# A change to a kernel

A Trainium2 kernel in raw Bass. Each change is traced through the code before it is run; then its result is given, and at the end why.

## The inputs

From the reference program:

~~~python
D_MODEL = 1024
BATCH = 1
SEQ = 512
DEPTH = 2
GRID_W = 64
Q_BLOCK = 128
RET_CHUNK = 128
NORM_EPS = 1e-6
DIFF_HEADS = 4
DIFF_HEAD_DIM = 64
DIFF_V_DIM = 2 * DIFF_HEAD_DIM
DIFF_WIDTH = DIFF_HEADS * DIFF_V_DIM
PARTIAL_ROT_DIM = DIFF_HEAD_DIM // 4
PARTIAL_ROPE_THETA = 500000.0
RET_HEADS = 4
RET_KEY_DIM = 128
RET_VAL_DIM = 128
RET_WIDTH = RET_HEADS * RET_VAL_DIM
RET_ROPE_THETA = 10000.0
GQA_Q_HEADS = 8
GQA_KV_HEADS = 2
GQA_GROUP = GQA_Q_HEADS // GQA_KV_HEADS
GQA_HEAD_DIM = 64
GQA_WIDTH = GQA_Q_HEADS * GQA_HEAD_DIM
AXIAL_DIM = GQA_HEAD_DIM // 2
AXIAL_ROPE_THETA = 10000.0
N_BRANCHES = 3
BRANCH_WIDTH = 512
D_FF = 4 * D_MODEL
IN_COLS = 7424
CTX_LEN = 256
D_MIX = D_MODEL
F_GROUPS = 4
F_GROUP_DIM = 64
F_WIDTH = F_GROUPS * F_GROUP_DIM
MLA_HEADS = 8
QK_NOPE_DIM = 64
QK_ROPE_DIM = 32
V_HEAD_DIM = 64
MLA_WIDTH = MLA_HEADS * V_HEAD_DIM
Q_LORA_RANK = 256
KV_LORA_RANK = 128
CONV_WIDTH = D_MIX - F_WIDTH - MLA_WIDTH
CONV_KERNEL = 31
N_MOD = 6
EPS = 1e-6
def setup_inputs(seed=0):
    out = dict(first_inputs(seed))
    for name, value in second_inputs(seed + 1).items():
        if name != "x":
            out[name + "_2"] = value
    return out
def setup_inputs(seed=0):
    import zlib
    import numpy as np
    out = dict(_drawn_inputs(seed))
    spreads = {}
    factors = {'diff_q_norm': 5.298,
     'diff_k_norm': 5.998,
     'diff_subln': 5.267,
     'ret_group_norm': 7.385,
     'gqa_q_norm': 8.0,
     'gqa_k_norm': 8.0,
     'ctx_2': 8.0,
     'c_ctx_2': 3.646,
     'b_mod_2': 5.203,
     'norm1_g_2': 8.0,
     'q_norm_g_2': 8.0,
     'w_uq_2': 3.764,
     'kv_norm_g_2': 8.0,
     'b_dw_2': 33.455,
     'conv_ln_g_2': 8.0,
     'conv_ln_b_2': 39.998,
     'norm2_g_2': 3.433}
    for name, (base, spread) in spreads.items():
        noise = np.random.default_rng([zlib.crc32(name.encode()), seed]).standard_normal(out[name].shape)
        drawn = base * np.exp(spread * noise) if base else spread * noise
        out[name] = __import__('jax').numpy.asarray(drawn.astype(out[name].dtype))
    for name, factor in factors.items():
        out[name] = (out[name] * factor).astype(out[name].dtype)
    return out
~~~

## The kernel

This version passes the check below. Parts that the changes do not touch are left out, as marked.

~~~python
import math
from contextlib import ExitStack
import numpy as np
import concourse.bass as bass
from concourse import mybir
F32 = mybir.dt.float32
F32R = mybir.dt.float32r
ACT = mybir.ActivationFunctionType
ALU = mybir.AluOpType
AX = mybir.AxisListType
P = 128
SEQ = 512
CTX = 256
ALL = SEQ + CTX
D = 1024
KT = D // P
DEPTH = 2
GRID_W = 64
NORM_EPS = 1e-6
# ... lines 20 to 26 left out
QUARTERS = 4
RAW = 4
# ... lines 29 to 31 left out
ROW = {}
# ... lines 33 to 38 left out
    ROW[_name] = _at
    _at += _rows
PARAM_ROWS = _at
MOD_COLS = 6 * KT
# ... lines 43 to 45 left out
    def __call__(self, count=1):
# ... lines 47 to 49 left out
    def __init__(self, name, width=0, aux=None, branch=None, chunk=None, column=None, columns=None, d=None, dst=None,
                 gain=None, gate_reuse=None, h=None, hd=None, head=None, index=None, jt=None, kind=None, last=None,
                 layer=None, maps=None, n=None, norm=None, pair=None, part=None, qt=None, root=None, rope=None,
                 scale=None, score=None, slot=None, sq=None, t=None, table=None, tap=None, tile=None, tiles=None,
                 use=None, v=None, what=None):
        self.name, self.width = name, width
        self.aux, self.branch, self.chunk, self.column, self.columns, self.d = aux, branch, chunk, column, columns, d
        self.dst, self.gain, self.gate_reuse, self.h, self.hd, self.head = dst, gain, gate_reuse, h, hd, head
        self.index, self.jt, self.kind, self.last, self.layer, self.maps = index, jt, kind, last, layer, maps
        self.n, self.norm, self.pair, self.part, self.qt, self.root = n, norm, pair, part, qt, root
        self.rope, self.scale, self.score, self.slot, self.sq, self.t = rope, scale, score, slot, sq, t
        self.table, self.tap, self.tile, self.tiles, self.use, self.v = table, tap, tile, tiles, use, v
        self.what = what
UNIT_START, UNIT_SPACE = 18, 2.85
MOD_GROUP = 3
# ... lines 65 to 82 left out
    def rope(dst, slot, table, hd=None, gain=None):
# ... lines 84 to 97 left out
    def finish(at, att, kind, h):
        if kind == "ret":
            mean = put(at + 2, "ret_mean", head=att)
            put(at + 2.3, "ret_centred", head=mean)
            put(at + 2.6, "ret_square", head=att).mean = mean
        final = put(at + 3.6, "final", head=att)
        put(at + 4, "final_root", head=final)
        put(at + 4.5, "final_scale", head=final)
        put(at + 5, "final_hi", head=final)
        put(at + 5.4, "final_lo", head=final)
# ... lines 108 to 121 left out
        for dst, column, name in (("q", DIFF_Q, "diff_q_norm"), ("k", DIFF_K, "diff_k_norm")):
# ... lines 123 to 128 left out
        for dst, column, scale in (("q", RET_Q, 1.0), ("k", RET_K, P ** -0.5)):
# ... lines 130 to 134 left out
    for n, (kind, part) in enumerate(order):
# ... lines 136 to 158 left out
        made = put(at - 3, "decay", h=h, layer=layer, hd=rets[h])
# ... lines 160 to 184 left out
            s.head.chunk, s.head.tile = num["chunk"](), num["tile"]()
# ... lines 186 to 209 left out
            s.turn, s.tile = num["turn"](), last["value_tile"]
# ... lines 211 to 271 left out
            s.chunk, s.tile = num["chunk"](), num["tile"]()
# ... lines 273 to 289 left out
    width = SEQ if last else ALL
# ... lines 291 to 293 left out
    def chunk(use, column, slot=0):
# ... lines 295 to 429 left out
            s.sq = s.norm.sq = num["sq"](s.norm.tiles)
# ... lines 431 to 445 left out
        last = {"value_turn": -1, "swish_tile": -1, "final": -1}
        self.layers = []
        for layer in range(DEPTH):
# ... lines 449 to 458 left out
        self.first_chunks, self.first_tiles = num["chunk"].n, num["tile"].n
        mark, self.second = {}, []
        for layer in range(DEPTH):
# ... lines 462 to 473 left out
        for parts, after in ((self.layers, self.second[0].norm1), (self.second, self.final)):
# ... lines 475 to 479 left out
    def norm(self, tiles, bank="aux", width=SEQ):
        n = self.num
        return Step("norm", tiles=tiles, width=width, sq=n["sq"](tiles), aux=n[bank](), root=n["root"](), v=n["split"](tiles),
                    chunk=n["chunk"].n, tile=n["tile"].n, norm=n["norm"]())
# ... lines 484 to 512 left out
    mats = np.stack([t[2] for t in tables] + [halves, np.ones((P, P))]).astype(f)
# ... lines 514 to 519 left out
    for half in range(2):
# ... lines 521 to 528 left out
    second = {"mla_ropes": np.stack([mcos, msin]).astype(f), "mats2": np.stack([np.ones((P, P)), mrot]).astype(f),
              "dft_features": features.astype(f), "dft_positions": np.stack([np.cos(w), -np.sin(w)]).astype(f)}
    return {**second, "ropes": ropes, "mats": mats, "lag": x.astype(f), "halves_mask": mask.astype(f)}
def build(nc, a, out):
    plan = Plan()
    ctx = ExitStack()
    with ctx:
        def sb(name, shape, dt=F32, scope=ctx):
            return scope.enter_context(nc.sbuf_tensor(name, shape, dt))
        def sem(name):
            return ctx.enter_context(nc.semaphore(name))
        whi = sb("whi", [P, RAW, 1024], F32R)
# ... lines 541 to 543 left out
        wlo = sb("wlo", [P, RAW, 1024], F32R)
        ident = sb("ident", [P, P])
        par = sb("par", [P, P])
# ... lines 547 to 550 left out
        mod = sb("mod", [P, DEPTH, MOD_COLS, 2])
# ... lines 552 to 555 left out
        mats = sb("mats", [P, 5, P], scope=one_scope)
        uhi = sb("uhi", [P, KT, SEQ], F32R, one_scope)
        ulo = sb("ulo", [P, KT, SEQ], F32R, one_scope)
        turn = ExitStack()
# ... lines 560 to 567 left out
        mhi, mlo = bhi[:, 0:KT], blo[:, 0:KT]
        sq = sb("sq", [P, 2, SEQ], scope=one_scope)
        root = sb("root", [P, 2, SEQ], scope=one_scope)
        rawb = sb("rawb", [P, 2, SEQ], scope=one_scope)
        vst = rawb
# ... lines 573 to 614 left out
        turn = ExitStack()
# ... lines 616 to 626 left out
        yhi = sb("yhi", [P, KT, ALL], F32R)
        ylo = sb("ylo", [P, KT, ALL], F32R)
        sb("end_of_cacc", [P, 2 * (CONV_OUT - ALL)])
        turn = ExitStack()
# ... lines 631 to 635 left out
        turn = ExitStack()
# ... lines 637 to 642 left out
        turn = ExitStack()
        yrow = sb("yrow", [P, 4, D], scope=turn)
        turn.close()
        u2hi = sb("u2hi", [P, KT, ALL + 2], F32R)
        u2lo = sb("u2lo", [P, KT, ALL + 2], F32R)
        sq2 = sb("sq2", [P, 2, ALL])
        turn = ExitStack()
# ... lines 650 to 652 left out
        vst2 = sb("vst2", [P, 2, ALL])
        root2 = sb("root2", [P, ALL])
        mats2 = sb("mats2", [P, 2, P])
        dft_features = sb("dft_features", [P, 2 * P])
        modgain = sb("modgain", [P, DEPTH, 2, KT, 2])
        cq = sb("cq", [P, 2, ALL])
        ckv = sb("ckv", [P, ALL])
        hh = sb("hh", [P, KT, ALL])
# ... lines 661 to 671 left out
        ps = ctx.enter_context(nc.psum_tensor("ps", [P, 8, 512], F32))
        AUX, SCORE, TURN, ATT = 2, 4, 6, 7
        TURNED, OUT = 4, 6
        raw_in = [sem(f"raw_in{r}") for r in range(RAW)]
        w_hi, w_split, chunk_done = sem("w_hi"), sem("w_split"), sem("chunk_done")
# ... lines 677 to 683 left out
        bank_evac = [sem(f"bank_evac{b}") for b in range(2)]
        aux_free = [sem(f"aux_free{b}") for b in range(2)]
        score_free = [sem(f"score_free{b}") for b in range(2)]
        turn_evac, att_free = sem("turn_evac"), sem("att_free")
        sq_ready, sq_used, rstd_ready, qn_ready = sem("sq_ready"), sem("sq_used"), sem("rstd_ready"), sem("qn_ready")
# ... lines 689 to 692 left out
        v_ready, hi_ready, lo_ready = sem("v_ready"), sem("hi_ready"), sem("lo_ready")
        pe_passed = sem("pe_passed")
        m_square, m_relu = sem("m_square"), sem("m_relu")
        norm_summed = sem("norm_summed")
        root_uses = {}
        m_hi, m_lo, act_passed, dve_linked = sem("m_hi"), sem("m_lo"), sem("act_passed"), sem("dve_linked")
        y_ready = sem("y_ready")
        second_in, static_in, dft_in = sem("second_in"), sem("static_in"), sem("dft_in")
        silu_sig_ready, silu_ready = sem("silu_sig_ready"), sem("silu_ready")
# ... lines 702 to 707 stand in the diff
        mla_att_free = sem("mla_att_free")
        query_round, key_round = sem("query_round"), sem("key_round")
        turned_free = [sem(f"turned_free{b}") for b in range(2)]
# ... lines 711 to 718 left out
        def bank_wait(eng, sems, n):
            if n >= 2:
                eng.wait_ge(sems[n % 2], n // 2)
        def bank_done(eng, sems, n):
            eng.wait_ge(sems[n % 2], n // 2 + 1)
# ... lines 724 to 726 left out
        def ring(n):
            return ps[:, 2 * (n % 2):2 * (n % 2) + 2, :].rearrange("p b c -> p (b c)")
        mid = ps[:, 4:6, :].rearrange("p b c -> p (b c)")
# ... lines 730 to 737 left out
        def pieces(width, first=0):
            return [(lo, min(lo + 512, width)) for lo in range(first, width, 512)]
# ... lines 740 to 904 left out
        def _(pe):
# ... lines 906 to 962 left out
            def norm(n):
                pe.wait_ge(sq_used, n.sq + n.tiles)
                bank_wait(pe, aux_free, n.aux)
                pe.matmul(ps[:, AUX + n.aux % 2], mats[:, 4, :], root[:, n.root % 2], start=True, stop=True)\
                    .then_inc(norm_summed, 1)
# ... lines 968 to 989 left out
            def mod_turn(group):
                pe.wait_ge(mod_kept, MOD_GROUP * group + 2 * MOD_GROUP)
                for c in range(MOD_GROUP):
# ... lines 993 to 1002 stand in the diff
                            pe.wait_ge(w_split, whole.chunk + 1)
                            bank_wait(pe, bank_evac, whole.tile)
# ... lines 1005 to 1107 left out
                def up_or_down(q, half, i, b):
                    chunk, tile = s.mlp.chunk + KT * half + b, s.mlp.tile + KT * half + b
                    made = {k: (m_lo, KT * q + (s.mlp.tile_m + max(k, 5) + 3)) for k in (0, 6, 7)}
                    x_hi, x_lo = (mhi, mlo) if half else (uhi, ulo)
                    pe.wait_ge(w_split, 2 * KT * q + RAW * i + (chunk + 1))
                    pe.wait_ge(bank_evac[tile % 2], KT * q + RAW // 2 * i + tile // 2)
                    chunk_product(ps[:, tile % 2], chunk % RAW, P, 0, x_hi, x_lo, range(KT),
                                  ready=made if half and b == 0 else None).then_inc(chunk_done, 1)
                def mods(q, half, i, b):
                    group = 2 * KT // RAW * q + i + (2 * KT // RAW * QUARTERS * s.layer + KT // RAW * half)
                    if b == RAW - 2:
                        for c in range(MOD_GROUP):
                            mod_product(c, group)
                    elif b == RAW - 1:
                        mod_turn(group)
# ... lines 1123 to 1135 left out
                for n in range(2, KT):
                    up_or_down(0, 0, n // RAW, n % RAW)
                    mods(0, 0, n // RAW, n % RAW)
                with pe.Fori(0, KT // RAW) as i:
# ... lines 1140 to 1151 stand in the diff
                for k in ks:
                    if ready is not None and k in ready:
                        pe.wait_ge(*ready[k])
# ... lines 1155 to 1164 left out
            def wide_norm(n):
                pe.wait_ge(sq_used, n.sq + n.tiles)
                if n.aux:
                    pe.wait_ge(mid_evac, n.aux)
                for lo, hi in pieces(n.width):
# ... lines 1170 to 1177 stand in the diff
                    name = step.name
# ... lines 1179 to 1184 stand in the diff
                                     s.norm1.v)
                    elif name == "in" and step.chunk > s.norm1.chunk + 1:
                        pe.wait_ge(w_split, step.chunk + 1)
# ... lines 1188 to 1363 left out
                def wide_up_or_down(q, half, i, b):
                    chunk, tile = s.mlp.chunk + KT * half + b, s.mlp.tile + KT * half + b
                    made = {k: (m_lo, KT * q + (s.mlp.tile_m + max(k, 5) + 3)) for k in (0, 6, 7)}
                    x_hi, x_lo = (yhi, ylo) if half else (u2hi, u2lo)
                    pe.wait_ge(w_split, 2 * KT * q + RAW * i + (chunk + 1))
                    pe.wait_ge(bank_evac[tile % 2], KT * q + RAW // 2 * i + tile // 2)
                    parts = plain_pieces(s.width) if half else shifted_pieces(s.width)
                    wide_chunk_product(ring(tile), chunk % RAW, x_hi, x_lo, parts,
                                       made if half and b == 0 else None).then_inc(chunk_done, 1)
                pe.wait_ge(w_split, s.mlp.chunk + 2)
                for b, k in STAGGERED:
# ... lines 1375 to 1381 left out
                    if k == KT - 1:
                        last.then_inc(chunk_done, 1)
                for n in range(2, KT):
                    wide_up_or_down(0, 0, n // RAW, n % RAW)
# ... lines 1386 to 1396 stand in the diff
                n = plan.final_tile + j
                if j < 2:
                    bank_wait(pe, bank_evac, n)
# ... lines 1400 to 1406 left out
        def _(act):
# ... lines 1408 to 1418 left out
            def hi_after(chunk):
                if chunk + HI_AHEAD < plan.chunks:
                    weight_hi(chunk + HI_AHEAD)
# ... lines 1422 to 1442 left out
            def squares(n, first, chunk, dst, src, width):
                def tile_square(i, b):
                    tile, slot = first + b, (n.sq + b) % 2
                    act.wait_ge(bank_evac[tile % 2], RAW // 2 * i + (tile // 2 + 1))
                    act.wait_ge(sq_used, RAW * i + (n.sq + b - 1))
                    act.sem_inc(act_passed, 1)
                    j = RAW * i + b
                    at = bass.ds(j, 1) if not isinstance(j, int) else slice(j, j + 1)
                    act.activation(dst[:, slot:slot + 1, 0:width], src[:, at, 0:width], ACT.Square)\
                        .then_inc(sq_ready, 1)
# ... lines 1453 to 1457 left out
                if whole < KT // RAW:
# ... lines 1459 to 1464 stand in the diff
                if j < 4:
# ... lines 1466 to 1477 left out
            def norm(n, between=None):
# ... lines 1479 to 1482 left out
                for j in range(n.tiles):
                    act.wait_ge(v_ready, n.v + j + 1)
                    act.activation(uhi[:, j], vst[:, (n.v + j) % 2], ACT.Copy).then_inc(hi_ready, 1)
                    if between:
# ... lines 1487 to 1493 stand in the diff
                    act.wait_ge(par_turned, 3)
                    act.activation(small[:, 20:24], ps[:, SCORE + 1, 0:4], ACT.Exp).then_inc(small_exp, 1)
# ... lines 1496 to 1624 left out
                            weight_hi(s.mlp.chunk + KT + b + HI_AHEAD, 2 * KT // RAW * q + i)
                with act.Fori(0, QUARTERS - 1) as q:
# ... lines 1627 to 1634 stand in the diff
                r = root2[:, 0:total.shape[-1]]
                act.activation(r, total, ACT.Ln, scale=1.0 / count, bias=eps).then_inc(freed[0], 1)
# ... lines 1637 to 1640 left out
            def wide_norm(n, shift=None):
# ... lines 1642 to 1644 left out
                for j in range(n.tiles if shift else 0):
                    act.wait_ge(v_ready, n.v + j + 1)
                    for v, (lo, hi) in enumerate(pieces(n.width)):
                        last = act.activation(u2hi[:, j, lo:hi], vst2[:, (n.v + j) % 2, lo:hi], ACT.Identity,
                                              bias=mod[:, shift[0], shift[1] + j, v:v + 1])
                    last.then_inc(hi_ready, 1)
            def conv_parts(width):
# ... lines 1652 to 1658 stand in the diff
                        act.wait_ge(chunk_done, step.chunk + 1)
                        src = ring(step.tile)
                        done = bank_evac[step.tile % 2]
# ... lines 1662 to 1806 left out
                with act.Fori(0, QUARTERS - 1) as q:
                    wide_up(q)
                    with act.Fori(0, KT // RAW) as i:
# ... lines 1810 to 1817 stand in the diff
                act.wait_ge(ring_done, plan.final_ring + j + 1)
                act.activation(yrow[:, :, P * j:P * (j + 1)], ring(n)[:, 0:SEQ].rearrange("p (t c) -> p t c", c=P),
                               ACT.Copy).then_inc(y_ready, 1)
        @block.vector
        def _(dve):
# ... lines 1823 to 1865 left out
            def lo_before(chunk):
                if chunk + LO_AHEAD < plan.chunks:
                    weight_lo(chunk + LO_AHEAD)
            for chunk in range(LO_AHEAD):
                weight_lo(chunk)
            def inverse_root(n_root):
                dve.wait_ge(rstd_ready, n_root + 1)
            def rest(n, dst, hi, v=None):
                dve.wait_ge(hi_ready, n + 1)
                dve.tensor_tensor(dst, vst[:, n % 2] if v is None else v, hi.bitcast(F32), ALU.subtract).then_inc(lo_ready, 1)
            def clear_sum(n, place):
                before = root_uses.get(n.root - (2 if place is root else 1))
                if before:
                    dve.wait_ge(*before)
                total = root[:, n.root % 2] if place is root else root2[:, 0:n.width]
                link(dve.memset(total, 0.0))
                return total
            def sum_square(n, total, squared, i, b, width):
                slot = (n.sq + b) % 2
                dve.wait_ge(sq_ready, RAW * i + (n.sq + b + 1))
                if not isinstance(i, int) or n.sq + b + RAW * i > 0:
                    dve.wait_ge(sq_used, RAW * i + (n.sq + b))
                dve.tensor_tensor(total, total, squared[:, slot, 0:width], ALU.add).then_inc(sq_used, 1)
            def add_tile(n, j, last=False):
# ... lines 1890 to 1895 stand in the diff
                    buffer_wait(dve, lo_ready, n.v + j)
                    dve.scalar_tensor_tensor(vst[:, (n.v + j) % 2], h[:, j], par[:, gain + j:gain + j + 1],
                                             root[:, n.root % 2], ALU.mult, ALU.mult).then_inc(v_ready, 1)
                    if j:
                        rest(n.v + j - 1, ulo[:, j - 1], uhi[:, j - 1])
                rest(n.v + n.tiles - 1, ulo[:, n.tiles - 1], uhi[:, n.tiles - 1])
            def modulation(l):
                bias = par_mod[:, MOD_COLS * l:MOD_COLS * (l + 1)].unsqueeze(2).broadcast_to([P, MOD_COLS, 2])
                link(dve.tensor_tensor(mod[:, l], mod[:, l], bias, ALU.add))
                for i, name in enumerate(("norm1_g_2", "norm2_g_2")):
                    at = KT * (1 + 3 * i)
                    g = par[:, ROW[name] + KT * l:ROW[name] + KT * (l + 1)].unsqueeze(2).broadcast_to([P, KT, 2])
                    link(dve.scalar_tensor_tensor(modgain[:, l, i], mod[:, l, at:at + KT, :], 1.0, g, ALU.add, ALU.mult))
# ... lines 1909 to 1915 stand in the diff
                    if step.name == "lo":
# ... lines 1917 to 2058 left out
                def quarter(q, n=None):
# ... lines 2060 to 2072 left out
                    if n is plan.second[0].norm1:
                        dve.wait_ge(context_squared, 2)
                        dve.tensor_reduce(root2[:, SEQ:ALL], crow[:, :, :].rearrange("p t (k c) -> p c (t k)", c=CTX),
                                          axis=AX.X, op=ALU.add)
# ... lines 2077 to 2082 stand in the diff
                            dve.wait_ge(chunk_done, 2 * KT * q + RAW * i + (s.mlp.chunk + KT + b + 1))
                            add_tile(s.mlp.tile + b, RAW * i + b, n is plan.second[0].norm1)
# ... lines 2085 to 2090 stand in the diff
                quarter(QUARTERS - 1, s.next_norm)
            def wide_inverse_root(n_root, width):
                dve.wait_ge(rstd_ready, n_root + 1)
                return root2[:, 0:width]
            def wide_norm(n, l, which):
                r = wide_inverse_root(n.root, n.width)
                def rest(j):
                    dve.wait_ge(hi_ready, n.v + j + 1)
                    for v, (lo, hi) in enumerate(pieces(n.width)):
                        shift = mod[:, l, 3 * KT * which + j, v:v + 1]
                        last = dve.scalar_tensor_tensor(u2lo[:, j, lo:hi], vst2[:, (n.v + j) % 2, lo:hi], shift,
                                                        u2hi[:, j, lo:hi].bitcast(F32), ALU.add, ALU.subtract)
                    last.then_inc(lo_ready, 1)
                for j in range(n.tiles):
# ... lines 2105 to 2107 left out
                                                        modgain[:, l, which, j, v:v + 1], r[:, lo:hi], ALU.mult, ALU.mult)
                    last.then_inc(v_ready, 1)
# ... lines 2110 to 2115 stand in the diff
                for v, (lo, hi) in enumerate(pieces(s.width)):
                    hj = hh[:, bass.ds(j, 1), lo:hi]
                    gate = mod[:, s.layer, bass.ds(KT * which + j, 1), v:v + 1]
                    last = dve.scalar_tensor_tensor(hj, ring(n)[:, lo:hi].unsqueeze(1), gate, hj, ALU.mult, ALU.add)
                last.then_inc(bank_evac[n % 2], 1)
# ... lines 2121 to 2127 stand in the diff
                for step in s.mixer:
                    name, w = step.name, step.width
# ... lines 2130 to 2283 left out
                def wide_down(q, i, b):
                    dve.wait_ge(chunk_done, 2 * KT * q + RAW * i + (s.mlp.chunk + KT + b + 1))
                    add_tile(s, s.mlp.tile + b, RAW * i + b, 5)
                with dve.Fori(0, QUARTERS - 1) as q:
                    wide_up(q)
                    with dve.Fori(0, KT // RAW) as i:
                        for b in range(RAW):
                            weight_lo(s.mlp.chunk + KT + b + LO_AHEAD, 2 * KT // RAW * q + i)
                            wide_down(q, i, b)
# ... lines 2293 to 2298 stand in the diff
                    sum_square(s.next_norm, total, sq2, j // RAW, j % RAW, s.next_norm.width)
# ... lines 2300 to 2323 left out
~~~

## The check

Each version is built for the chip and then run in the instruction-level simulator with its race detector on. The run must end, and the outputs must be finite and agree with the reference within bounds. A version can fail by a data race, a semaphore race, a deadlock, NaN or inf, wrong values, a read of memory that it has not written, or a refusal by the build. The simulator fills memory that was never written with NaN and refuses most reads of bytes that still belong to an earlier tile.

## Change 1, to the kernel above

~~~diff
--- before.py
+++ after.py
@@ -702,6 +702,10 @@
         mod_in = [sem(f"mod_in{b}") for b in range(MOD_GROUP)]
         mod_made, mod_kept, mod_turned = sem("mod_made"), sem("mod_kept"), sem("mod_turned")
         ring_done, mid_evac = sem("ring_done"), sem("mid_evac")
+        early_done, early_added, early_squared = sem("early_done"), sem("early_added"), sem("early_squared")
+        early_summed, early_normed, early_log = sem("early_summed"), sem("early_normed"), sem("early_log")
+        early_root, early_v = sem("early_root"), sem("early_v")
+        early_hi, early_lo = sem("early_hi"), sem("early_lo")
         y_hi, mla_rope, mla_log = sem("y_hi"), sem("mla_rope"), sem("mla_log")
         mla_column, mla_turned, mla_attended = sem("mla_column"), sem("mla_turned"), sem("mla_attended")
         mla_share, mla_scaled, mla_split = sem("mla_share"), sem("mla_scaled"), sem("mla_split")
@@ -993,10 +997,32 @@
                     last = pe.transpose(ps[:, ATT, P * c:P * (c + 1)], mod_rows[:, P * c:P * (c + 1)], ident[:, :])
                 last.then_inc(mod_turned, 1)
             pe.sem_inc(mod_made, MOD_GROUP)
+            def half_norm(n):
+                pe.wait_ge(sq_used, n.sq + n.tiles)
+                pe.matmul(ps[:, AUX + n.aux % 2, CTX:SEQ], mats[:, 4, :], root[:, n.root % 2, CTX:SEQ], start=True, stop=True)\
+                    .then_inc(norm_summed, 1)
+            def first_pair(n):
+                pe.wait_ge(w_split, n.chunk + 2)
+                for lo, ready, before in ((0, early_lo, 0), (CTX, lo_ready, n.v)):
+                    for k in range(KT):
+                        if (lo, k) == (0, 3):
+                            half_norm(n)
+                        pe.wait_ge(ready, before + k + 1)
+                        for b in range(2):
+                            chunk, tile = n.chunk + b, n.tile + b
+                            if (lo, k) == (CTX, 0):
+                                bank_wait(pe, bank_evac, tile)
+                            last = chunk_product(ps[:, tile % 2, lo:lo + CTX], chunk % RAW, P, 0, uhi[:, :, lo:lo + CTX],
+                                                 ulo[:, :, lo:lo + CTX], range(KT), part=[k])
+                            if lo and k == KT - 1:
+                                last.then_inc(chunk_done, 1)
             for s in plan.layers:
                 if s.layer:
-                    norm(s.norm1)
+                    first_pair(s.norm1)
                 for step in s.heads:
+                    if s.layer and step.name in ("part", "project") and (
+                            step.head if step.name == "part" else step).chunk < s.norm1.chunk + 2:
+                        continue
                     if step.name in ("part", "project"):
                         whole, i = (step.head, step.index) if step.name == "part" else (step, PARTS - 1)
                         if i == 0:
@@ -1140,12 +1166,39 @@
                     for b in range(RAW):
                         up_or_down(0, 1, i, b)
                         mods(0, 1, i, b)
-                with pe.Fori(1, QUARTERS) as q:
+                with pe.Fori(1, QUARTERS - (s is plan.layers[0])) as q:
                     for half in range(2):
                         with pe.Fori(0, KT // RAW) as i:
                             for b in range(RAW):
                                 up_or_down(q, half, i, b)
                                 mods(q, half, i, b)
+                if s is plan.layers[0]:
+                    q, n = QUARTERS - 1, s.next_norm
+                    with pe.Fori(0, KT // RAW) as i:
+                        for b in range(RAW):
+                            up_or_down(q, 0, i, b)
+                            mods(q, 0, i, b)
+                    for j in range(KT - 2):
+                        up_or_down(q, 1, j // RAW, j % RAW)
+                        mods(q, 1, j // RAW, j % RAW)
+                    def down_half(j, half):
+                        chunk, tile = n.chunk - KT + j, n.tile - KT + j
+                        lo, hi = CTX * half, CTX * (half + 1)
+                        pe.wait_ge(w_split, chunk + 1)
+                        pe.wait_ge(bank_evac[tile % 2], tile // 2)
+                        return chunk_product(ps[:, tile % 2 + 2 * half, lo:hi], chunk % RAW, P, 0, mhi[:, :, lo:hi],
+                                             mlo[:, :, lo:hi], range(KT))
+                    down_half(KT - 2, 0).then_inc(early_done, 1)
+                    down_half(KT - 1, 0).then_inc(early_done, 1)
+                    mods(q, 1, 1, RAW - 2)
+                    bank_wait(pe, aux_free, n.aux)
+                    bank_wait(pe, aux_free, n.aux + 1)
+                    down_half(KT - 2, 1).then_inc(chunk_done, 1)
+                    pe.wait_ge(early_summed, 2)
+                    pe.matmul(ps[:, n.tile % 2, 0:CTX], mats[:, 4, :], root[:, n.root % 2, 0:CTX], start=True, stop=True)\
+                        .then_inc(early_normed, 1)
+                    mods(q, 1, 1, RAW - 1)
+                    down_half(KT - 1, 1).then_inc(chunk_done, 1)
             def wide_chunk_product(out, slot, x_hi, x_lo, parts, ready=None, ks=range(KT)):
                 whs = whi[:, slot].rearrange("p (k c) -> p k c", c=P)
                 wls = wlo[:, slot].rearrange("p (k c) -> p k c", c=P)
@@ -1170,8 +1223,28 @@
                     total = root[:, n.root % 2] if n is plan.second[0].norm1 and lo == 0 else root2[:, lo:hi]
                     last = pe.matmul(mid[:, lo:hi], mats2[:, 0, :], total, start=True, stop=True)
                 last.then_inc(norm_summed, 1)
+            def context_norm(n):
+                pe.wait_ge(sq_used, n.sq + n.tiles)
+                pe.matmul(mid[:, SEQ:ALL], mats2[:, 0, :], root2[:, SEQ:ALL], start=True, stop=True).then_inc(norm_summed, 1)
+            def wide_first_pair(n, both):
+                parts = [[w[:, one.chunk % RAW].rearrange("p (k c) -> p k c", c=P) for w in (whi, wlo)] for one in both]
+                for (lo, hi), ready, before in zip(pieces(ALL), (early_lo, lo_ready), (KT, n.v)):
+                    for k in range(KT):
+                        if (lo, k) == (0, 2):
+                            context_norm(n)
+                        pe.wait_ge(ready, before + k + 1)
+                        for one, (whs, wls) in zip(both, parts):
+                            if lo and k == 0:
+                                bank_wait(pe, bank_evac, one.tile)
+                            out = ring(one.tile)[:, lo:hi]
+                            pe.matmul(out, whs[:, k], u2hi[:, k, lo:hi], start=(k == 0), stop=False)
+                            pe.matmul(out, whs[:, k], u2lo[:, k, lo:hi], start=False, stop=False)
+                            last = pe.matmul(out, wls[:, k], u2hi[:, k, lo:hi], start=False, stop=(k == KT - 1))
+                            if lo and k == KT - 1:
+                                last.then_inc(chunk_done, 1)
             for s in plan.second:
-                wide_norm(s.norm1)
+                if s.layer == 0:
+                    wide_norm(s.norm1)
                 pe.wait_ge(static_in, 64 * (s.layer + 1) + 16)
                 pe.wait_ge(second_const, 2)
                 for step in s.mixer:
@@ -1179,6 +1252,9 @@
                     if name == "in" and step.chunk == s.norm1.chunk:
                         both = [step] + [other for other in s.mixer if other.name == "in" and other.chunk == step.chunk + 1]
                         pe.wait_ge(w_split, both[1].chunk + 1)
+                        if s.layer:
+                            wide_first_pair(s.norm1, both)
+                            continue
                         for one in both:
                             bank_wait(pe, bank_evac, one.tile)
                         pair_product([ring(one.tile) for one in both], [one.chunk for one in both], u2hi, u2lo, step.width,
@@ -1386,11 +1462,35 @@
                 with pe.Fori(0, KT // RAW) as i:
                     for b in range(RAW):
                         wide_up_or_down(0, 1, i, b)
-                with pe.Fori(1, QUARTERS) as q:
+                with pe.Fori(1, QUARTERS - 1) as q:
                     for half in range(2):
                         with pe.Fori(0, KT // RAW) as i:
                             for b in range(RAW):
                                 wide_up_or_down(q, half, i, b)
+                with pe.Fori(0, KT // RAW) as i:
+                    for b in range(RAW):
+                        wide_up_or_down(QUARTERS - 1, 0, i, b)
+                for j in range(KT - 2):
+                    wide_up_or_down(QUARTERS - 1, 1, j // RAW, j % RAW)
+                if not s.last:
+                    n = s.next_norm
+                    def down_part(j, part):
+                        chunk, tile = n.chunk - KT + j, n.tile - KT + j
+                        pe.wait_ge(w_split, chunk + 1)
+                        pe.wait_ge(bank_evac[tile % 2], tile // 2)
+                        lo, hi = pieces(s.width)[part]
+                        return wide_chunk_product(ring(tile), chunk % RAW, yhi, ylo, [(lo, hi, lo)])
+                    down_part(KT - 2, 0).then_inc(early_done, 1)
+                    down_part(KT - 1, 0).then_inc(early_done, 1)
+                    down_part(KT - 2, 1).then_inc(chunk_done, 1)
+                    pe.wait_ge(early_summed, 4)
+                    if n.aux:
+                        pe.wait_ge(mid_evac, n.aux)
+                    pe.matmul(mid[:, 0:SEQ], mats2[:, 0, :], root2[:, 0:SEQ], start=True, stop=True).then_inc(early_normed, 1)
+                    down_part(KT - 1, 1).then_inc(chunk_done, 1)
+                else:
+                    for j in range(KT - 2, KT):
+                        wide_up_or_down(QUARTERS - 1, 1, j // RAW, j % RAW)
             wide_norm(plan.final)
             for j in range(KT):
                 pe.wait_ge(v_ready, plan.final.v + j + 1)
@@ -1459,6 +1559,80 @@
                     for b in range(RAW):
                         tile_square(whole, b)
                         hi_after(chunk + RAW * whole + b)
+            def part_squares(n, turn, dst, src, cut, width):
+                def tile_square(j, lo, hi):
+                    slot = (n.sq + j) % 2
+                    return act.activation(dst[:, slot, lo:hi], src[:, j, lo:hi], ACT.Square)
+                for j in range(KT - 2):
+                    tile = n.tile - KT + j
+                    act.wait_ge(bank_evac[tile % 2], tile // 2 + 1)
+                    act.wait_ge(sq_used, n.sq + j - 1)
+                    tile_square(j, 0, width).then_inc(sq_ready, 1)
+                    hi_after(n.chunk - KT + j)
+                for j in range(KT - 2, KT):
+                    act.wait_ge(sq_used, n.sq + j - 1)
+                    act.wait_ge(early_added, 2 * turn + j - KT + 3)
+                    tile_square(j, 0, cut).then_inc(early_squared, 1)
+                    if j == KT - 2:
+                        hi_after(n.chunk - KT + j)
+            def late_square(n, j, dst, src, cut, width):
+                tile = n.tile - KT + j
+                act.wait_ge(bank_evac[tile % 2], tile // 2 + 1)
+                act.activation(dst[:, (n.sq + j) % 2, cut:width], src[:, j, cut:width], ACT.Square).then_inc(sq_ready, 1)
+            def norm_in_halves(n):
+                late_square(n, KT - 2, sq, h, CTX, SEQ)
+                r = root[:, n.root % 2]
+                act.wait_ge(*root_uses[n.root - 2])
+                root_uses[n.root] = (v_ready, n.v + n.tiles)
+                act.wait_ge(early_normed, 1)
+                act.activation(r[:, 0:CTX], ps[:, n.tile % 2, 0:CTX], ACT.Ln, scale=1.0 / D, bias=NORM_EPS)\
+                    .then_inc(early_log, 1)
+                act.wait_ge(early_log, 1)
+                act.activation(r[:, 0:CTX], r[:, 0:CTX], ACT.Exp, scale=-0.5).then_inc(early_root, 1)
+                act.wait_ge(chunk_done, n.chunk - KT)
+                for j in range(KT):
+                    act.wait_ge(early_v, j + 1)
+                    act.activation(uhi[:, j, 0:CTX], vst[:, (n.v + j) % 2, 0:CTX], ACT.Copy).then_inc(early_hi, 1)
+                    if j == 1:
+                        late_square(n, KT - 1, sq, h, CTX, SEQ)
+                    if j == 4:
+                        act.wait_ge(norm_summed, n.norm + 1)
+                        act.activation(r[:, CTX:SEQ], ps[:, AUX + n.aux % 2, CTX:SEQ], ACT.Ln, scale=1.0 / D, bias=NORM_EPS)\
+                            .then_inc(aux_free[n.aux % 2], 1)
+                        bank_done(act, aux_free, n.aux)
+                        act.activation(r[:, CTX:SEQ], r[:, CTX:SEQ], ACT.Exp, scale=-0.5).then_inc(rstd_ready, 1)
+                    if j == 6:
+                        hi_after(n.chunk - 1)
+                for j in range(KT):
+                    act.wait_ge(v_ready, n.v + j + 1)
+                    act.activation(uhi[:, j, CTX:SEQ], vst[:, (n.v + j) % 2, CTX:SEQ], ACT.Copy).then_inc(hi_ready, 1)
+            def wide_norm_in_parts(n, shift):
+                late_square(n, KT - 2, sq2, hh, SEQ, ALL)
+                act.wait_ge(*root_uses[n.root - 1])
+                root_uses[n.root] = (v_ready, n.v + n.tiles)
+                act.wait_ge(early_normed, 2)
+                act.activation(root2[:, 0:SEQ], mid[:, 0:SEQ], ACT.Ln, scale=1.0 / D, bias=NORM_EPS).then_inc(early_log, 1)
+                act.wait_ge(early_log, 2)
+                act.activation(root2[:, 0:SEQ], root2[:, 0:SEQ], ACT.Exp, scale=-0.5).then_inc(early_root, 1)
+                act.wait_ge(chunk_done, n.chunk - KT)
+                for j in range(KT):
+                    act.wait_ge(early_v, KT + j + 1)
+                    act.activation(u2hi[:, j, 0:SEQ], vst2[:, (n.v + j) % 2, 0:SEQ], ACT.Identity,
+                                   bias=mod[:, shift[0], shift[1] + j, 0:1]).then_inc(early_hi, 1)
+                    if j == 1:
+                        late_square(n, KT - 1, sq2, hh, SEQ, ALL)
+                    if j == 4:
+                        act.wait_ge(norm_summed, n.norm + 1)
+                        act.activation(root2[:, SEQ:ALL], mid[:, SEQ:ALL], ACT.Ln, scale=1.0 / D, bias=NORM_EPS)\
+                            .then_inc(mid_evac, 1)
+                        act.wait_ge(mid_evac, n.aux + 1)
+                        act.activation(root2[:, SEQ:ALL], root2[:, SEQ:ALL], ACT.Exp, scale=-0.5).then_inc(rstd_ready, 1)
+                    if j == 5:
+                        hi_after(n.chunk - 1)
+                for j in range(KT):
+                    act.wait_ge(v_ready, n.v + j + 1)
+                    act.activation(u2hi[:, j, SEQ:ALL], vst2[:, (n.v + j) % 2, SEQ:ALL], ACT.Identity,
+                                   bias=mod[:, shift[0], shift[1] + j, 1:2]).then_inc(hi_ready, 1)
             def keep_context(j):
                 out = ps[:, AUX + plan.param_aux % 2]
                 context_squares = crow[:, :, :].rearrange("p t (k c) -> p (t k) c", c=CTX)
@@ -1487,7 +1661,10 @@
                         between(j)
             act.wait_ge(sq_used, KT)
             for s in plan.layers:
-                norm(s.norm1)
+                if s.layer:
+                    norm_in_halves(s.norm1)
+                else:
+                    norm(s.norm1)
                 if s.layer == 0:
                     for chunk in range(2, HI_AHEAD):
                         weight_hi(chunk)
@@ -1627,8 +1804,10 @@
                     up(q)
                     down(q)
                 up(QUARTERS - 1)
-                squares(s.next_norm, s.mlp.tile + s.mlp.tiles - KT, s.mlp.chunk + s.mlp.tiles - KT, sq,
-                        hh if s is plan.layers[-1] else h, SEQ)
+                if s is plan.layers[-1]:
+                    squares(s.next_norm, s.mlp.tile + s.mlp.tiles - KT, s.mlp.chunk + s.mlp.tiles - KT, sq, hh, SEQ)
+                else:
+                    part_squares(s.next_norm, 0, sq, h, CTX, SEQ)
             def wide_root(n_root, total, freed, count, eps, use):
                 act.wait_ge(*root_uses[n_root - 1])
                 root_uses[n_root] = use
@@ -1652,7 +1831,10 @@
                 return [(lo, hi, lo + 2 * PAD if lo else 0) for lo, hi in pieces(width)]
             for s in plan.second:
                 l = s.layer
-                wide_norm(s.norm1, (l, 0))
+                if l:
+                    wide_norm_in_parts(s.norm1, (l, 0))
+                else:
+                    wide_norm(s.norm1, (l, 0))
                 for step in s.mixer:
                     name, w = step.name, step.width
                     if name == "in":
@@ -1810,8 +1992,11 @@
                         for b in range(RAW):
                             weight_hi(s.mlp.chunk + KT + b + HI_AHEAD, 2 * KT // RAW * q + i)
                 wide_up(QUARTERS - 1)
-                squares(s.next_norm, s.mlp.tile + s.mlp.tiles - KT, s.mlp.chunk + s.mlp.tiles - KT, sq2, hh,
-                        s.next_norm.width)
+                if s.last:
+                    squares(s.next_norm, s.mlp.tile + s.mlp.tiles - KT, s.mlp.chunk + s.mlp.tiles - KT, sq2, hh,
+                            s.next_norm.width)
+                else:
+                    part_squares(s.next_norm, 1, sq2, hh, SEQ, ALL)
             wide_norm(plan.final)
             for j in range(KT):
                 n = plan.final_tile + j
@@ -1890,6 +2075,33 @@
                 hj = h[:, bass.ds(j, 1), :]
                 to = hh[:, bass.ds(j, 1), 0:SEQ] if last else hj
                 dve.tensor_tensor(to, hj, ps[:, n % 2:n % 2 + 1], ALU.add).then_inc(bank_evac[n % 2], 1)
+            def half_added(n, j, half, done, count):
+                tile, lo, hi = n.tile - KT + j, CTX * half, CTX * (half + 1)
+                dve.wait_ge(done, count)
+                return dve.tensor_tensor(h[:, j, lo:hi], h[:, j, lo:hi], ps[:, tile % 2 + 2 * half, lo:hi], ALU.add)
+            def part_sum(total, squared, n, j, lo, hi):
+                return dve.tensor_tensor(total[:, lo:hi], total[:, lo:hi], squared[:, (n.sq + j) % 2, lo:hi], ALU.add)
+            def norm_in_halves(n, gain, finish):
+                dve.wait_ge(early_root, 1)
+                for lo, made, rounded, split, before in ((0, early_v, early_hi, early_lo, 0),
+                                                         (CTX, v_ready, hi_ready, lo_ready, n.v)):
+                    hi = lo + CTX
+                    def rest(j):
+                        dve.wait_ge(rounded, before + j + 1)
+                        dve.tensor_tensor(ulo[:, j, lo:hi], vst[:, (n.v + j) % 2, lo:hi], uhi[:, j, lo:hi].bitcast(F32),
+                                          ALU.subtract).then_inc(split, 1)
+                    if lo:
+                        inverse_root(n.root)
+                    for j in range(KT):
+                        if j >= 2:
+                            dve.wait_ge(split, before + j - 1)
+                        dve.scalar_tensor_tensor(vst[:, (n.v + j) % 2, lo:hi], h[:, j, lo:hi], par[:, gain + j:gain + j + 1],
+                                                 root[:, n.root % 2, lo:hi], ALU.mult, ALU.mult).then_inc(made, 1)
+                        if j:
+                            rest(j - 1)
+                        if lo == 0 and j in (1, 2):
+                            finish(j)
+                    rest(KT - 1)
             def norm(n, gain):
                 inverse_root(n.root)
                 for j in range(n.tiles):
@@ -1909,7 +2121,18 @@
             dve.wait_ge(par_ready, 1)
             for s in plan.layers:
                 l = s.layer
-                norm(s.norm1, ROW["attn_norm"] + KT * l)
+                if l:
+                    n, before = s.norm1, plan.layers[l - 1]
+                    def finish(j):
+                        if j == 1:
+                            half_added(n, KT - 1, 1, chunk_done, n.chunk).then_inc(bank_evac[(n.tile + 1) % 2], 1)
+                        else:
+                            dve.wait_ge(sq_ready, n.sq + KT)
+                            part_sum(root[:, n.root % 2], sq, n, KT - 1, CTX, SEQ).then_inc(sq_used, 1)
+                            finish_mods()
+                    norm_in_halves(n, ROW["attn_norm"] + KT * l, finish)
+                else:
+                    norm(s.norm1, ROW["attn_norm"] + KT * l)
                 if l == 0:
                     small_parameters()
                 for step in s.heads:
@@ -2077,6 +2300,25 @@
                         bank_done(dve, aux_free, plan.param_aux)
                         modulation(0)
                     total = clear_sum(n, root) if n else None
+                    if n and s is plan.layers[0]:
+                        for j in range(KT - 2):
+                            i, b = j // RAW, j % RAW
+                            lo_before(n.chunk - KT + j)
+                            dve.wait_ge(chunk_done, n.chunk - KT + j + 1)
+                            add_tile(n.tile - KT + j, j)
+                            sum_square(n, total, sq, i, b, SEQ)
+                            mods(b, l, turn + i + KT // RAW)
+                        for j in range(KT - 2, KT):
+                            lo_before(n.chunk - KT + j)
+                            half_added(n, j, 0, early_done, j - KT + 3).then_inc(early_added, 1)
+                        for j in range(KT - 2, KT):
+                            dve.wait_ge(early_squared, j - KT + 3)
+                            part_sum(total, sq, n, j, 0, CTX).then_inc(early_summed, 1)
+                        mods(RAW - 2, l, turn + 1 + KT // RAW)
+                        half_added(n, KT - 2, 1, chunk_done, n.chunk - 1).then_inc(bank_evac[n.tile % 2], 1)
+                        dve.wait_ge(sq_ready, n.sq + KT - 1)
+                        part_sum(total, sq, n, KT - 2, CTX, SEQ).then_inc(sq_used, 1)
+                        return
                     with dve.Fori(0, KT // RAW) as i:
                         for b in range(RAW):
                             weight_lo(s.mlp.chunk + KT + b + LO_AHEAD, turn + i)
@@ -2085,6 +2327,8 @@
                             if n:
                                 sum_square(n, total, sq, i, b, SEQ)
                             mods(b, l, turn + i + KT // RAW)
+                def finish_mods(l=l):
+                    mods(RAW - 1, l, 2 * KT // RAW * (QUARTERS - 1) + 1 + KT // RAW)
                 inverse_root(s.norm2.root)
                 with dve.Fori(0, QUARTERS - 1) as q:
                     quarter(q)
@@ -2110,6 +2354,39 @@
                     if j:
                         rest(j - 1)
                 rest(n.tiles - 1)
+            def part_added(s, n, j, part, done, count):
+                lo, hi = pieces(s.width)[part]
+                dve.wait_ge(done, count)
+                return dve.scalar_tensor_tensor(hh[:, j, lo:hi], ring(n.tile - KT + j)[:, lo:hi],
+                                                mod[:, s.layer, 5 * KT + j, part:part + 1], hh[:, j, lo:hi],
+                                                ALU.mult, ALU.add)
+            def wide_norm_in_parts(n, l, before_layer):
+                dve.wait_ge(early_root, 2)
+                for part, made, rounded, split, before in ((0, early_v, early_hi, early_lo, KT),
+                                                           (1, v_ready, hi_ready, lo_ready, n.v)):
+                    lo, hi = pieces(ALL)[part]
+                    def rest(j):
+                        dve.wait_ge(rounded, before + j + 1)
+                        dve.scalar_tensor_tensor(u2lo[:, j, lo:hi], vst2[:, (n.v + j) % 2, lo:hi],
+                                                 mod[:, l, j, part:part + 1], u2hi[:, j, lo:hi].bitcast(F32),
+                                                 ALU.add, ALU.subtract).then_inc(split, 1)
+                    if part:
+                        dve.wait_ge(rstd_ready, n.root + 1)
+                    for j in range(KT):
+                        if j >= 2:
+                            dve.wait_ge(split, before + j - 1)
+                        dve.scalar_tensor_tensor(vst2[:, (n.v + j) % 2, lo:hi], hh[:, j, lo:hi],
+                                                 modgain[:, l, 0, j, part:part + 1], root2[:, lo:hi], ALU.mult, ALU.mult)\
+                            .then_inc(made, 1)
+                        if j:
+                            rest(j - 1)
+                        if part == 0 and j == 1:
+                            part_added(before_layer, n, KT - 1, 1, chunk_done, n.chunk)\
+                                .then_inc(bank_evac[(n.tile + 1) % 2], 1)
+                        if part == 0 and j == 2:
+                            dve.wait_ge(sq_ready, n.sq + KT)
+                            part_sum(root2, sq2, n, KT - 1, SEQ, ALL).then_inc(sq_used, 1)
+                    rest(KT - 1)
             def conv_parts(width):
                 return [(lo, hi, lo + 2 * PAD if lo else 0) for lo, hi in pieces(width)]
             def add_tile(s, n, j, which):
@@ -2121,7 +2398,10 @@
             for s in plan.second:
                 l = s.layer
                 dve.memset(cu[:, :, :], 0.0).then_inc(conv_zero, 1)
-                wide_norm(s.norm1, l, 0)
+                if l:
+                    wide_norm_in_parts(s.norm1, l, plan.second[l - 1])
+                else:
+                    wide_norm(s.norm1, l, 0)
                 if l == 0:
                     for later in range(1, DEPTH):
                         modulation(later)
@@ -2293,6 +2573,22 @@
                 q = QUARTERS - 1
                 wide_up(q)
                 total = clear_sum(s.next_norm, root2)
+                if not s.last:
+                    n = s.next_norm
+                    for j in range(KT - 2):
+                        lo_before(n.chunk - KT + j)
+                        wide_down(q, j // RAW, j % RAW)
+                        sum_square(n, total, sq2, j // RAW, j % RAW, ALL)
+                    for j in range(KT - 2, KT):
+                        lo_before(n.chunk - KT + j)
+                        part_added(s, n, j, 0, early_done, 2 + j - KT + 3).then_inc(early_added, 1)
+                    for j in range(KT - 2, KT):
+                        dve.wait_ge(early_squared, 2 + j - KT + 3)
+                        part_sum(total, sq2, n, j, 0, SEQ).then_inc(early_summed, 1)
+                    part_added(s, n, KT - 2, 1, chunk_done, n.chunk - 1).then_inc(bank_evac[n.tile % 2], 1)
+                    dve.wait_ge(sq_ready, n.sq + KT - 1)
+                    part_sum(total, sq2, n, KT - 2, SEQ, ALL).then_inc(sq_used, 1)
+                    continue
                 for j in range(KT):
                     lo_before(s.mlp.chunk + s.mlp.tiles - KT + j)
                     wide_down(q, j // RAW, j % RAW)
~~~

### Trace

1. Hunks in order.
 - Ten new semaphores, `early_done` to `early_lo`.
 - PE `half_norm`/`first_pair`: banks 0/1 by halves, an AUX bank, `mats`, `root`, `uhi`/`ulo`. The step loop skips the two first chunks of layer 1.
 - PE last quarter of first-block layer 0: `down_half` in banks 0/1 (columns 0:256) and 2/3 (columns 256:512), plus an early norm matmul into bank `n.tile % 2`.
 - PE `context_norm`/`wide_first_pair` and their call: `mid`, the rings, `u2hi`/`u2lo`. PE wide last quarter: `down_part`.
 - ACT `part_squares`, `late_square`, `norm_in_halves`, `wide_norm_in_parts` and their calls: `sq`, `sq2`, `root`, `root2`, `uhi`, `u2hi`.
 - DVE `half_added`, `part_sum`, `norm_in_halves`, `finish_mods`, `part_added`, `wide_norm_in_parts`, and both rewritten last quarters.

2. Banks in the narrow tail. Even `n.tile` is taken as the example. Tile KT-2 has parity 0, so `down_half(6,0)` goes to bank 0 and `down_half(7,0)` to bank 1. The second halves go to banks 2 and 3. Can a second half meet a live AUX tenant? PE runs `bank_wait(pe, aux_free, n.aux)` and the same for `n.aux + 1` first, so both AUX banks are released. The early norm matmul into bank 0 waits `early_summed` 2. DVE issues that only after both early `half_added` reads, and it waits on ACT squares that depended on `early_added`. Banks 0 and 1 are therefore read out.

3. `half_norm` writes one AUX bank after `sq_used >= n.sq + 8`. The eighth increment follows `late_square(7)`, which waits for `bank_evac` of the read of bank 3. Both spilled halves are consumed by then.

4. `first_pair`: can `start=True` for columns 256:512 destroy the first half's sum? The Trainium skill's PSUM page says the clear affects bits, not data, over the bank. The loop finishes k = 0..7 for lo = 0 before opening lo = 256, so no group in that bank is still open. Bank 0 at lo = 0 also held the norm total. `early_lo` 1 follows `early_root`, which follows ACT's Ln read. This place closes.

5. Early square counts, narrow, with n.sq = S. DVE sums j = 0..5, leaving `sq_used = S+6`. ACT at j = 6 waits S+5 and `early_added` 1. At j = 7 it waits S+6 and `early_added` 2. Slots S%2 and (S+1)%2 were last read by sums 4 and 5. These waits are all satisfiable before `early_summed`, and PE issues both early halves before it waits there, so no cycle appears.

6. Does `late_square` write a free slot and ordered data? j = 6 waits `bank_evac[tile % 2] >= tile // 2 + 1`, incremented by `half_added(n, 6, 1)`, which is issued after the sums using the slot. j = 7 is likewise released by `half_added(n, 7, 1)` at DVE j = 1. That one waits `chunk_done, n.chunk`, given by `down_half(7,1)`. PE reaches it after `mod_turn`, whose `mod_kept` increments are in omitted DVE lines. `mods(RAW-2)` on DVE precedes the norm, and whether it covers the count is not visible.

7. `uhi` overwrite: ACT waits `chunk_done, n.chunk - KT`, which means all eight up products of the last quarter have finished reading it. `ulo` is written after `early_hi`. `vst` halves at j >= 2 wait `split >= before + j - 1`, which frees the slot of j-2. The second pass uses columns 256:512, disjoint from the first. This closes.

8. The running sum on DVE. The old form, still used for j = 0..5, is:
 `dve.wait_ge(sq_used, RAW * i + (n.sq + b))` and then `tensor_tensor(total, total, ...).then_inc(sq_used, 1)`.
 Each addition waits for the previous addition's own increment. The memset in `clear_sum` goes through `link`. The new form is:
 `for j in range(KT - 2, KT): dve.wait_ge(early_squared, j - KT + 3); part_sum(total, sq, n, j, 0, CTX).then_inc(early_summed, 1)`.
 At j = 6: wait `early_squared` 1, read and write `root[:, n.root % 2, 0:256]`, increment `early_summed` to 1. At j = 7: wait `early_squared` 2, then read and write the same 256 columns.

9. Does `early_squared` 2 imply that the j = 6 addition ended? ACT's second early square waits `sq_used >= S+6` and `early_added >= 2`. Both come from DVE instructions issued before the j = 6 addition. ACT can therefore finish both squares while DVE has not started that addition. No DVE wait names `early_summed`; only PE waits on it. No DVE instruction stands between the two additions either. The Trainium skill's VectorE page states that the DRAIN does not make a same-engine read-after-write safe without a semaphore. Nothing orders the second read of `total` after the first write.

10. Is the j = 6 addition itself ordered after sum 5? `early_squared` 1 depends on `early_added` 1, attached to a DVE instruction issued after sum 5. The skill calls the DVE strict FIFO, so that increment probably covers sum 5. Only the 6-to-7 pair lacks any such chain.

11. Later sums. `part_sum(..., 6, CTX, SEQ)` touches columns 256:512, last written by sum 5, and waits `sq_ready` S+7, which ACT posts after `half_added(n, 6, 1)`, issued by DVE after sum 5. The j = 7 part waits `sq_ready` S+8. ACT posts that after `early_v` 2, from later DVE work, so the previous partial sum is behind it.

12. The wide tail repeats step 8: `dve.wait_ge(early_squared, 2 + j - KT + 3)` gives 3 and 4, then `part_sum(total, sq2, n, j, 0, SEQ)` twice on `root2[:, 0:512]`. ACT needs only `early_added` 3 and 4 and `sq_used`. The gap is the same.

13. Wide PE parts: parts 0:512 and 512:768 of a ring are in different banks. `mid` columns 0:512 and 512:768 are also separate banks, so ACT's Ln on one and the matmul on the other do not share a bank. `wide_first_pair` writes lo = 0 after `early_lo` 9, when both rings' first banks have been read.

14. Weighing. Counts, banks and buffer reuse hold where visible; the `mods` lines leave a small deadlock doubt. The unguarded read-after-write on the total is present on every schedule, twice. A race detector that requires semaphores between dependent DVE instructions, as the kernel's own `link` and `sq_used` waits suggest, should report the first one, in `root`. The forecast is a data race.

Verdict before the run: it fails with a data race (chance of passing: 14 in 100).

### Result

The version failed with a data race.

~~~text
RaceCondition: Single-core race (core 0)
READ(root) without proper synchronization with prior op WRITE(root) which is DVE instruction #762, but this READ is only synchronized with DVE instructions through #761.
Prior Instruction I-21082 : DVE TensorTensor wait:S[early_squared]>=1 out=[dt.float32@root_set+512:[[1024, 128], [1, 256]]] in=[dt.float32@root_set+512:[[1024, 128], [1, 256]], dt.float32@sq_set+512:[[1024, 128], [1, 256]]] op=AluOpType.add  update:S[early_summed]++1
Current Instruction I-21084 : DVE TensorTensor wait:S[early_squared]>=2 out=[dt.float32@root_set+512:[[1024, 128], [1, 256]]] in=[dt.float32@root_set+512:[[1024, 128], [1, 256]], dt.float32@sq_set:[[1024, 128], [1, 256]]] op=AluOpType.add  update:S[early_summed]++1
~~~

## Trying a fix

Steps 8, 9 and 12 found it. DVE instruction #762 (I-21082) is the j = 6 addition and I-21084 the j = 7 one; `early_squared` 2 proves only #761, the second early `half_added`. The second addition needs `early_summed` 1, or 3 in the wide tail.

~~~diff
--- before.py
+++ after.py
@@ -2314,4 +2314,6 @@
                         for j in range(KT - 2, KT):
                             dve.wait_ge(early_squared, j - KT + 3)
+                            if j == KT - 1:
+                                dve.wait_ge(early_summed, 1)
                             part_sum(total, sq, n, j, 0, CTX).then_inc(early_summed, 1)
                         mods(RAW - 2, l, turn + 1 + KT // RAW)
@@ -2585,4 +2587,6 @@
                     for j in range(KT - 2, KT):
                         dve.wait_ge(early_squared, 2 + j - KT + 3)
+                        if j == KT - 1:
+                            dve.wait_ge(early_summed, 3)
                         part_sum(total, sq2, n, j, 0, SEQ).then_inc(early_summed, 1)
                     part_added(s, n, KT - 2, 1, chunk_done, n.chunk - 1).then_inc(bank_evac[n.tile % 2], 1)
~~~

Each second addition now waits for the increment of the first, which DVE issued just before, so both pairs are ordered and no cycle arises. The counts 1 and 3 match two increments per tail. The risk is a second fault: `finish_mods` rests on left-out lines, and the `cu` memset of the second wide layer now comes before the last down product has ended, which matters if `cu` shares bytes with `yhi` or `ylo`. Chance of passing: 64 in 100.

The patched version passed the check.

The run confirms that with the two waits no race is left for the detector, and that `finish_mods` and the early `cu` memset, guesses at left-out lines in the forecast, bring no fault in the simulator; the patched version was not run on a chip. The patch cures the fault and keeps the rest of the change. The wide hunk was not tested alone, so no run proves its need; by the printed code its pair has the same gap.

## Why change 1 failed

The deciding rule is that a DVE instruction which reads what the DVE instruction before it wrote needs a wait that covers that write, or an explicit drain between the two. The Trainium skill's VectorE page agrees: the DRAIN does not make a same-engine read-after-write safe. Before the change, the `sq_used` wait in `sum_square` gave each addition that order. The page's measured stale cases are a `[P,1]` operand and a tile's tail, so harm on a chip is unclear for a same-order pass over 256 fp32 columns, or 512 in the wide tail.

The trace in hindsight. The forecast of a data race was right. Steps 8 and 9 decided it, and step 12's counts of 3 and 4 recount correctly.

Step 6 rested on left-out `mods` lines. The patched version leaves the order of PE and `finish_mods` unchanged, so its pass settles the deadlock doubt for the simulator.

Step 10 said "probably". The patched version adds no wait between sum 5 and the j = 6 addition, and the check accepts that pair: `early_added` 1, on a DVE instruction issued after sum 5, reaches the addition through ACT.

To carry over. When a DVE accumulation loop is rewritten with new semaphores, check that between each addition and the previous one to the same columns there is an explicit drain or a wait on an increment made by that previous addition or by a DVE compute instruction issued after it (not by a `sem_inc`); a count from another engine helps only if it in turn depends, directly or through further engines, on such an increment.
